# A change to a kernel

A Trainium2 kernel in Tile. Each change is traced through the code before it is run; then its result is given, and at the end why.

## The inputs

From the reference program:

~~~python
D_MODEL = 1024
BATCH = 1
SEQ = 512
DEPTH = 2
N_MIXERS = 2
CHUNK = 64
RMS_EPS = 1e-6
RWKV_HEAD = 64
RWKV_HEADS = D_MODEL // RWKV_HEAD
DECAY_LORA = max(32, int(round(1.8 * D_MODEL ** 0.5 / 32)) * 32)
A_LORA = max(32, int(round(1.8 * D_MODEL ** 0.5 / 32)) * 32)
GATE_LORA = max(32, int(round(0.6 * D_MODEL ** 0.8 / 32)) * 32)
GN_EPS = 64e-5
N_SHIFT_MIX = 6
SGU_BLOCK = 128
D_SGU = D_MODEL
SGU_GROUPS = 8
SGU_GROUP_DIM = D_SGU // SGU_GROUPS
LN_EPS = 1e-5
D_FF = -(-8 * D_MODEL // (3 * 256)) * 256
N_A = (DEPTH + 1) // N_MIXERS + (0 if N_MIXERS == 2 else 0)
N_B = DEPTH // N_MIXERS
kernel_name = "rwkv7_sgu_interleaved_sandwich_trunk"
_drawn_inputs = setup_inputs
def setup_inputs(seed: int = 0) -> dict:
    key = jax.random.key(seed)
    ks = jax.random.split(key, 32)
    D = D_MODEL
    nrm = lambda k, shape, scale: jax.random.normal(k, shape, jnp.float32) * scale
    return {
        "x": nrm(ks[0], (BATCH, SEQ, D), 1.0),
        "norm_gains": 1.0 + nrm(ks[1], (DEPTH, 4, D), 0.1),
        "rwkv_mix": jax.random.uniform(ks[2], (N_A, N_SHIFT_MIX, D), jnp.float32),
        "rwkv_w_rkv": nrm(ks[3], (N_A, 3, D, D), D ** -0.5),
        "rwkv_w0": jax.random.uniform(ks[4], (N_A, D), jnp.float32, -6.5, -1.5),
        "rwkv_w1": nrm(ks[5], (N_A, D, DECAY_LORA), D ** -0.5),
        "rwkv_w2": nrm(ks[6], (N_A, DECAY_LORA, D), 0.5 * DECAY_LORA ** -0.5),
        "rwkv_a0": nrm(ks[7], (N_A, D), 0.1),
        "rwkv_a1": nrm(ks[8], (N_A, D, A_LORA), D ** -0.5),
        "rwkv_a2": nrm(ks[9], (N_A, A_LORA, D), 0.5 * A_LORA ** -0.5),
        "rwkv_g1": nrm(ks[10], (N_A, D, GATE_LORA), D ** -0.5),
        "rwkv_g2": nrm(ks[11], (N_A, GATE_LORA, D), GATE_LORA ** -0.5),
        "rwkv_k_k": 0.85 + nrm(ks[12], (N_A, D), 0.05),
        "rwkv_k_a": 1.0 + nrm(ks[13], (N_A, D), 0.05),
        "rwkv_r_k": -0.04 + nrm(ks[14], (N_A, RWKV_HEADS, RWKV_HEAD), 0.02),
        "rwkv_gn_w": 1.0 + nrm(ks[15], (N_A, D), 0.1),
        "rwkv_gn_b": nrm(ks[16], (N_A, D), 0.02),
        "rwkv_w_o": nrm(ks[17], (N_A, D, D), D ** -0.5),
        "sgu_w_in": nrm(ks[18], (N_B, D, 2 * D_SGU), D ** -0.5),
        "sgu_b_in": nrm(ks[19], (N_B, 2 * D_SGU), 0.02),
        "sgu_ln_w": 1.0 + nrm(ks[20], (N_B, D_SGU), 0.1),
        "sgu_ln_b": nrm(ks[21], (N_B, D_SGU), 0.02),
        "sgu_ws": nrm(ks[22], (N_B, SGU_GROUPS, SGU_BLOCK, SGU_BLOCK), SGU_BLOCK ** -0.5),
        "sgu_bs": 1.0 + nrm(ks[23], (N_B, SGU_GROUPS, SGU_BLOCK), 0.1),
        "sgu_w_out": nrm(ks[24], (N_B, D_SGU, D), D_SGU ** -0.5),
        "ffn_w_gate": nrm(ks[25], (DEPTH, D, D_FF), D ** -0.5),
        "ffn_w_up": nrm(ks[26], (DEPTH, D, D_FF), D ** -0.5),
        "ffn_w_down": nrm(ks[27], (DEPTH, D_FF, D), D_FF ** -0.5),
    }
def setup_inputs(seed=0):
    import zlib
    import numpy as np
    out = dict(_drawn_inputs(seed))
    spreads = {}
    factors = {'rwkv_w1': 3.001,
     'rwkv_w2': 2.974,
     'rwkv_gn_b': 2.967,
     'sgu_b_in': 4.129,
     'sgu_ln_b': 7.808}
    for name, (base, spread) in spreads.items():
        noise = np.random.default_rng([zlib.crc32(name.encode()), seed]).standard_normal(out[name].shape)
        drawn = base * np.exp(spread * noise) if base else spread * noise
        out[name] = __import__('jax').numpy.asarray(drawn.astype(out[name].dtype))
    for name, factor in factors.items():
        out[name] = (out[name] * factor).astype(out[name].dtype)
    return out
~~~

## The kernel

This version passes the check below. Parts that the changes do not touch are left out, as marked.

~~~python
from contextlib import ExitStack
import concourse.bass as bass
import concourse.tile as tile
from concourse import mybir
from concourse.masks import make_identity
F32 = mybir.dt.float32
F32R = mybir.dt.float32r
I32 = mybir.dt.int32
AF = mybir.ActivationFunctionType
ALU = mybir.AluOpType
P = 128
T = 512
D = 1024
KT = D // P
TT = T // P
H2 = 8
C = 64
NC = T // C
DFF = 2816
NJ = DFF // P
RMS_EPS = 1e-6
GN_EPS = 64e-5
LN_EPS = 1e-5
LN_HALF = -0.6931471805599453
BANKS_RWKV = dict(pa=(0,), pl=(1, 2), pt=(3, 4), pb=(5, 6), pe=(0, 7, 3, 4), us=(0,), yp=(7,), mp=(5,), pf=(6,),
                  h0=(1, 3, 5, 7), h1=(2, 4, 0, 6), tr=(1, 2))
BANKS = dict(pa=(3, 4, 0, 7), pb=(1, 2, 5, 6), h0=(1, 2, 5, 6), h1=(3, 4, 0, 7), tr=(1, 2, 5, 6))
SLOTS = 17
E2 = 7
PLAN = "P0 E0 P1 E1 P2 E2 P3 E3 X0 F0 B0 F1 V0 V1 V2 V3 B1 S0 F2 S1 F3 N0 B2 N1 B3 S2 N2 S3 N3".split()
XV = "xxxessss"
XSLOTS = 13
LAG = 2
DECAY = 0.5 * 0.6065306597126334
class Norm:
    def __init__(self, trunk, col):
        self.k, self.col = trunk, col
        self.hT, self.xts, self.y = [], [], []
    def step(self, tt, xt):
        k, nc = self.k, self.k.nc
        if not self.hT:
            self.hT = [k.slot([P, 2, T], F32R, "hT") for _ in range(KT)]
        self.xts.append(xt)
        tok = slice(tt * P, (tt + 1) * P)
        gain = lambda kt: k.vec[self.col][:, kt:kt + 1]
        for srcs in k.rows_T(xt, lambda n: k.bank("tr", n)):
            for kt, src in srcs:
                nc.scalar.activation(self.hT[kt][:, 0, tok], src, AF.Copy, scale=gain(kt))
            for kt, src in srcs:
                nc.vector.scalar_tensor_tensor(self.hT[kt][:, 1, tok], src, gain(kt), self.hT[kt][:, 0, tok].bitcast(F32),
                                               op0=ALU.mult, op1=ALU.subtract)
    def finish(self):
        k = self.k
        junk = k.sm.tile([P, D], F32, name="hn", tag="hn", bufs=2)
        for xt in self.xts:
            s = [k.sumsq(xt[:, c:c + 512], junk[:, c:c + 512]) for c in (0, 512)]
            y = k.sm.tile([P, 1], F32, name="y2", tag="y2", bufs=8)
            self.y.append(k.rsqrt1(s[1], k.part(s[0], 1.0 / D, RMS_EPS), 1.0 / D, y))
    def row(self):
        k, nc = self.k, self.k.nc
        t = k.sm.tile([P, D], F32, name="hn", tag="hn", bufs=2)
        yb, dg = t[:, 0:T], t[:, T:2 * T]
        pt = k.bank("tr", "yb")
        for tt in range(TT):
            nc.gpsimd.tensor_scalar(dg[:, tt * P:(tt + 1) * P], k.ident, self.y[tt][:, 0:1], None, op0=ALU.mult)
        nc.tensor.matmul(pt, k.ones, dg, start=True, stop=True)
        nc.scalar.copy(yb, pt)
        return yb
class Trunk:
    def __init__(self, ctx, tc, ins, out):
        self.ctx, self.tc, self.nc = ctx, tc, tc.nc
        self.i = ins
        self.out = out
        nc = tc.nc
        ep = ctx.enter_context
        self.const = ep(tc.tile_pool(name="const", bufs=1))
        self.wp = ep(tc.tile_pool(name="wp", bufs=2))
        self.xp = ep(tc.tile_pool(name="xp", bufs=TT))
        self.f0p = ep(tc.tile_pool(name="f0p", bufs=2))
        self.gp = ep(tc.tile_pool(name="gp", bufs=2))
        self.sm = ep(tc.tile_pool(name="sm", bufs=4))
        self.sp = ep(tc.tile_pool(name="sp", bufs=1))
        self.wx, self.nw = None, 0
        self.side = nc.vector
        self.ps = ep(tc.tile_pool(name="ps", bufs=1, space=bass.MemoryType.PSUM))
        self.tags, self.turn = BANKS_RWKV, {}
        self.ident = self.const.tile([P, P], F32, name="ident")
        make_identity(nc, self.ident)
        self.ones = self.const.tile([P, P], F32, name="ones")
        nc.gpsimd.memset(self.ones, 1.0)
        nc.scalar.activation(self.small("rr"), self.ones[:, 0:1], AF.Sqrt)
    def bank(self, tag, name):
        use = self.tags[tag]
        n = self.turn.get(use, 0)
        self.turn[use] = n + 1
        return self.ps.tile([P, 512], F32, name=name, tag=f"b{use[n % len(use)]}", bufs=1)
    def pa(self, name="pa"):
        return self.bank("pa", name)
    def pb(self, name="pb"):
        return self.bank("pb", name)
    def accs(self, half):
        return [self.bank("h1" if half else "h0", "acc") for _ in range(TT)]
    def slot(self, shape, dt, name, tag="s"):
        if tag == "x":
            return self.sx.tile(shape, dt, name=name, tag="x", bufs=XSLOTS)
        return self.sp.tile(shape, dt, name=name, tag="s", bufs=SLOTS)
    def split(self, hi, lo, src):
        self.nc.scalar.copy(hi, src)
        self.nc.vector.tensor_tensor(lo, src, hi.bitcast(F32), op=ALU.subtract)
    def weight(self, src, pool=False, spare=None):
        nc = self.nc
        shape = [P] + list(src.shape[1:])
        raw = self.wp.tile(shape, F32, name="wraw", tag="wraw", bufs=2)
        nc.sync.dma_start(out=raw, in_=src)
        self.nw += 1
        wp = self.wx if self.wx and self.nw % 2 else self.wp
        if spare:
            hi, lo = (spare(n, shape, F32R) for n in ("whi", "wlo"))
        else:
            hi = wp.tile(shape, F32R, name="whi", tag="whi", bufs=2)
            lo = wp.tile(shape, F32R, name="wlo", tag="wlo", bufs=2)
        if pool:
            nc.scalar.copy(hi, raw)
            nc.gpsimd.tensor_tensor(lo, raw, hi.bitcast(F32), op=ALU.subtract)
        else:
            self.split(hi, lo, raw)
        return hi, lo
    def mm3(self, out, lhs, rhs, start, stop):
        mm = self.nc.tensor.matmul
        mm(out, lhs[0], rhs[0], start=start, stop=False)
        mm(out, lhs[0], rhs[1], start=False, stop=False)
        mm(out, lhs[1], rhs[0], start=False, stop=stop)
    def rsqrt(self, ss, n, scale, eps):
        nc, sm = self.nc, self.sm
        v = nc.vector
        a = sm.tile([P, n], F32, name="nr_a", tag="nr_a")
        v.tensor_scalar(a, ss, scale, eps, op0=ALU.mult, op1=ALU.add)
        h = sm.tile([P, n], I32, name="nr_h", tag="nr_h")
        v.tensor_scalar(h, a.bitcast(I32), 1, None, op0=ALU.arith_shift_right)
        y = sm.tile([P, n], F32, name="nr_y", tag="nr_y")
        v.tensor_scalar(y.bitcast(I32), h, -1.0, float(0x5F3759DF), op0=ALU.mult, op1=ALU.add)
        t = sm.tile([P, n], F32, name="nr_t", tag="nr_t")
        for _ in range(3):
            v.tensor_tensor(t, y, y, op=ALU.mult)
            v.scalar_tensor_tensor(t, t, -0.5, a, op0=ALU.mult, op1=ALU.mult)
            v.scalar_tensor_tensor(y, t, 1.5, y, op0=ALU.add, op1=ALU.mult)
        return y
    def bcast_row(self, row):
        t = self.gp.tile([P, D], F32, name="gain", tag="gain", bufs=2)
        self.nc.gpsimd.dma_start(out=t, in_=row.partition_broadcast(P))
        return t
    def small(self, name):
        return self.sm.tile([P, 1], F32, name=name, tag=name, bufs=6 if name in ("rc", "rh") else 4)
    def sumsq(self, src, junk):
        s = self.small("ss")
        self.nc.scalar.activation(junk, src, AF.Square, accum_out=s)
        return s
    def part(self, s, scale, eps):
        g = self.side
        c, h = self.small("rc"), self.small("rh")
        g.tensor_scalar(c, s, scale, eps, op0=ALU.mult, op1=ALU.add)
        g.tensor_scalar(h, s, -0.5 * scale, -0.5 * eps, op0=ALU.mult, op1=ALU.add)
        return c, h
    def rsqrt1(self, s, part, scale, y=None):
        nc, v = self.nc, self.nc.vector
        c, h = part
        r, m, t = (self.small(n) for n in ("rr", "rm", "rt"))
        y = self.small("ry") if y is None else y
        nc.scalar.activation(r, s, AF.Sqrt, scale=scale, bias=c[:, 0:1])
        self.side.tensor_scalar(m, s, -0.5 * scale, h[:, 0:1], op0=ALU.mult, op1=ALU.add)
        v.reciprocal(r, r)
        v.scalar_tensor_tensor(t, r, m[:, 0:1], r, op0=ALU.mult, op1=ALU.mult)
        v.scalar_tensor_tensor(y, t, 1.5, r, op0=ALU.add, op1=ALU.mult)
        return y
    def rows_T(self, xt, bank):
        for q in range(2):
            pt = bank("ptr")
            for j in range(4):
                kt = q * 4 + j
                self.nc.tensor.transpose(pt[:, j * P:(j + 1) * P], xt[:, kt * P:(kt + 1) * P], self.ident)
            yield [(q * 4 + j, pt[:, j * P:(j + 1) * P]) for j in range(4)]
    def prenorm(self, col):
        return Norm(self, col)
    def start_x(self, xts, norm):
        for tt in range(TT):
            norm.step(tt, xts[tt])
        norm.finish()
    def out_proj(self, acts, wrows, nk, row, xts, store=None, tail=3, norm=None, spare=None):
        nc = self.nc
        v = nc.vector
        gain = self.bcast_row(row)
        nu = nk // 2
        cols = [slice(0, 512), slice(512, 1024)]
        late = (1, 1) if spare else (0, tail)
        accs, f0, part = [None, None], [], []
        def mms(half, k, tt, w):
            tok = slice(tt * P, (tt + 1) * P)
            hi, lo = acts(k)
            self.mm3(accs[half][tt], (hi[:, tok], lo[:, tok]), w, k == 0, k == nk - 1)
        def unit(half, u):
            own = spare if half and u < nu - late[1] else None
            hi, lo = self.weight(wrows(u)[:, :, cols[half]], spare=own)
            return [(2 * u + j, (hi[:, j, :], lo[:, j, :])) for j in range(2)]
        def first(half):
            accs[half] = self.accs(half)
            for u in range(nu - late[half]):
                for k, w in unit(half, u):
                    for tt in range(TT):
                        mms(half, k, tt, w)
        def post0(tt, junk):
            acc = accs[0][tt]
            s = self.sumsq(acc, junk)
            if tt % 2 == 0:
                f0.append(self.f0p.tile([P, 2, 512], F32, name="f0", tag="f0", bufs=2))
            v.tensor_tensor(f0[-1][:, tt % 2, :], acc, gain[:, cols[0]], op=ALU.mult)
            part.append(self.part(s, 1.0 / D, RMS_EPS))
            if tt == (0 if spare else TT - 1):
                nc.scalar.activation(junk[:, 0:1], part[tt][0], AF.Sqrt)
        def post1(tt, hn):
            acc, lo, hi = accs[1][tt], hn[:, 0:512], hn[:, 512:1024]
            s = self.sumsq(acc, lo)
            v.tensor_tensor(hi, acc, gain[:, cols[1]], op=ALU.mult)
            y = self.rsqrt1(s, part[tt], 1.0 / D)
            for f, c in ((f0[tt // 2][:, tt % 2, :], cols[0]), (hi, cols[1])):
                v.scalar_tensor_tensor(xts[tt][:, c], f, y[:, 0:1], xts[tt][:, c], op0=ALU.mult, op1=ALU.add)
                if store is not None and tt == TT - 1:
                    nc.sync.dma_start(out=store[tt * P:(tt + 1) * P, c], in_=xts[tt][:, c])
            if store is not None and tt < TT - 1:
                nc.sync.dma_start(out=store[tt * P:(tt + 1) * P, :], in_=xts[tt])
        hn_tile = lambda: self.sm.tile([P, D], F32, name="hn", tag="hn", bufs=2)
# ... lines 231 to 236 left out
        for tt in range(TT):
            for half in range(2):
                for k, w in ends[half]:
                    mms(half, k, tt, w)
            if norm and tt >= LAG:
                norm.step(tt - LAG, xts[tt - LAG])
            hn = hn_tile()
            if spare:
                post0(tt, hn[:, 512:1024])
            post1(tt, hn)
        if norm:
            for tt in range(TT - LAG, TT):
                norm.step(tt, xts[tt])
            norm.finish()
    def ffn(self, li, xts, norm, store=None, nxt=None):
        nc = self.nc
        gains = self.i["norm_gains"]
        wg = self.i["ffn_w_gate"][li].rearrange("(kt p) n -> p kt n", p=P)
        wu = self.i["ffn_w_up"][li].rearrange("(kt p) n -> p kt n", p=P)
        wd = self.i["ffn_w_down"][li].rearrange("(u j p) n -> u p j n", p=P, j=2)
        acts = []
        hT, yb = norm.hT, None
        def products(j, ws, acc, a, b):
            for w, ps in zip(ws, acc):
                for kt in range(KT):
                    self.mm3(ps[:, a:b], (w[0][:, kt, :], w[1][:, kt, :]), (hT[kt][:, 0, a:b], hT[kt][:, 1, a:b]),
                             kt == 0, kt == KT - 1)
        first = []
        for j in range(NJ):
            if not first:
                for n in range(j, j + 1):
                    cols = slice(n * P, (n + 1) * P)
                    first.append(([self.weight(w[:, :, cols], pool=n < 2) for w in (wg, wu)],
                                  [self.pa("gu") for _ in range(2)]))
                halves = ((0, 256), (256, 512)) if j < 2 else ((0, 512),)
                for a, b in halves:
                    for ws, acc in first:
                        products(j, ws, acc, a, b)
            pp = first.pop(0)[1]
            sg = self.fp.tile([P, T], F32, name="sg", tag="sg", bufs=1)
            yb = norm.row() if yb is None else yb
            nc.vector.tensor_tensor(sg, pp[0], yb, op=ALU.mult)
            nc.scalar.activation(sg, sg, AF.Silu)
            nc.vector.tensor_tensor(sg, sg, pp[1], op=ALU.mult)
            nc.gpsimd.tensor_tensor(sg, sg, yb, op=ALU.mult)
            act = self.slot([P, 2, T], F32R, "act", "x" if j < XSLOTS else "s")
            self.split(act[:, 0, :], act[:, 1, :], sg)
            acts.append(act)
        self.out_proj(lambda k: (acts[k][:, 0, :], acts[k][:, 1, :]), lambda u: wd[u], NJ, gains[li, 3], xts, store, norm=nxt)
    def load_features(self):
        nc, i = self.nc, self.i
        col = lambda t: t.rearrange("(k p) -> k p", p=P)
        groups = [[("gains", i["norm_gains"].rearrange("l n (k p) -> (l n k) p", p=P), 8 * KT),
                   ("b_in", col(i["sgu_b_in"][0, 0:D]), KT)],
                  [("mix", i["rwkv_mix"][0].rearrange("c (k p) -> (c k) p", p=P), 6 * KT)] +
                  [(n, col(i[n][0]), KT) for n in ("rwkv_w0", "rwkv_a0", "rwkv_k_k", "rwkv_k_a", "rwkv_gn_w", "rwkv_gn_b")] +
                  [("rwkv_r_k", i["rwkv_r_k"][0].rearrange("(k h) n -> k (h n)", h=2), KT)]]
        self.vec, turns = {}, []
        for n, group in enumerate(groups):
            size = sum(cnt for _, _, cnt in group)
            rows = self.slot([P, D], F32, "frows")[0:size, 0:P]
            vecT = self.const.tile([P, size], F32, name=f"vecT{n}")
            at = 0
            for name, src, cnt in group:
                nc.sync.dma_start(out=rows[at:at + cnt, :], in_=src)
                self.vec[name] = vecT[:, at:at + cnt]
                at += cnt
            turns.append((vecT, rows, size))
        for n in range(8):
            self.vec[f"g{n // 4}{n % 4}"] = self.vec["gains"][:, n * KT:(n + 1) * KT]
        def turn(n):
            vecT, rows, size = turns[n]
            pt = self.bank("pl", "vt")
            nc.tensor.transpose(pt[:, 0:size], rows, self.ident[0:size, 0:size])
            nc.vector.tensor_copy(vecT, pt[:, 0:size])
        turn(0)
        self.features = lambda: turn(1)
    def rwkv(self, x0, nxt):
        nc, i, tc = self.nc, self.i, self.tc
        v, a, g = nc.vector, nc.scalar, nc.gpsimd
        mm = nc.tensor.matmul
        with ExitStack() as ctx:
            ep = ctx.enter_context
            rp = ep(tc.tile_pool(name="rp", bufs=1))
            dp = ep(tc.tile_pool(name="dp", bufs=1, space=bass.MemoryType.DRAM))
            Vd = dp.tile([T, D], F32, name="Vd")
            sa = [dp.tile([P, 2, NC, 2, C], F32, name="sa") for _ in range(4)]
            sb = [dp.tile([P, 2, NC, 2, C], F32, name="sb") for _ in range(4)]
            od = dp.tile([KT, P, T], F32, name="od")
            def e(name, shape=(P, T), dt=F32):
                return rp.tile(list(shape), dt, name=name, tag="e", bufs=2)
            def el(name, shape=(P, T), dt=F32):
                return rp.tile(list(shape), dt, name=name, tag="el", bufs=2)
            def e2(name, shape=(P, 2, T), dt=F32):
                return rp.tile(list(shape), dt, name=name, tag="e2", bufs=E2)
            def s4(name, shape, dt=F32):
                return self.slot(shape, dt, name)
            def xslot(name, shape, dt=F32):
                return self.xp.tile(shape, dt, name=name, tag="x", bufs=TT)
            def gslot(name, shape):
                return self.gp.tile(shape, F32, name=name, tag="gain", bufs=2)
            rmask = rp.tile([P, NC, C], mybir.dt.bfloat16, name="rmask")
            g.memset(rmask, 1.0)
            g.memset(rmask[:, :, 0:1], 0.0)
            bones = rp.tile([P, P], F32, name="bones")
# ... lines 342 to 344 left out
            lnh = rp.tile([P, 1], F32, name="lnh")
            g.memset(lnh, LN_HALF)
            tiny = rp.tile([P, 2], F32, name="tiny")
            g.memset(tiny[:, 0:1], -1e-24)
            g.memset(tiny[:, 1:2], 1e-24)
            hsel = rp.tile([P, 2], F32, name="hsel")
# ... lines 351 to 353 left out
            id32 = rp.tile([P, 32], F32, name="id32")
# ... lines 355 to 357 left out
            bd = lambda name, shape: rp.tile(shape, F32, name=name, tag="bd", bufs=1)
# ... lines 359 to 380 left out
            halfb = rp.tile([P, 2, KT], F32, name="halfb")
            v.tensor_scalar(halfb[:, 0, :], self.vec["rwkv_w0"], 0.5, None, op0=ALU.mult)
            v.tensor_scalar(halfb[:, 1, :], self.vec["rwkv_a0"], -0.5, None, op0=ALU.mult)
            hka = rp.tile([P, 2, KT], F32, name="hka")
            v.tensor_scalar(hka[:, 0, :], self.vec["rwkv_k_a"], -1.0, None, op0=ALU.mult)
            v.tensor_scalar(hka[:, 1, :], self.vec["rwkv_k_a"], -1.0, 2.0, op0=ALU.mult, op1=ALU.add)
            nkk = rp.tile([P, KT], F32, name="nkk")
# ... lines 388 to 390 left out
            omix = rp.tile([P, 48], F32, name="omix")
# ... lines 392 to 394 left out
            def mixed(c, kt):
                t = e("xs")
                a.activation(t, hk(kt), AF.Copy, scale=omixv(c, kt))
                v.scalar_tensor_tensor(t, hs(kt), mixv(c, kt), t, op0=ALU.mult, op1=ALU.add)
                return t
            def mixed_split(c, where):
                r = []
                for kt in range(KT):
                    t = mixed(c, kt)
                    new = dict(x=xslot, s=s4, e=e2)[where[kt]]
                    s = new("xsp", [P, 2, T], F32R)
                    self.split(s[:, 0, :], s[:, 1, :], t)
                    r.append(s)
                return r
# ... lines 409 to 424 left out
            hid = rp.tile([P, 2, T], F32R, name="hid", tag="hid", bufs=1)
            self.split(hid[:, 0, :], hid[:, 1, :], hf)
            def feat_proj(w, xs, p):
                acc = self.bank("pl", "proj")
                hi, lo = self.weight(w.rearrange("(kt p) n -> p kt n", p=P)[:, :, p * P:(p + 1) * P])
                for kt in range(KT):
                    self.mm3(acc, (hi[:, kt, :], lo[:, kt, :]), (xs[kt][:, 0, :], xs[kt][:, 1, :]), kt == 0, kt == KT - 1)
                return acc
            def kr_proj(b):
                o = []
                for w, xs, n in ((wrkv[1], xk, "k"), (wrkv[0], xr, "r")):
                    t = e2(n)
                    for q in q2:
                        a.copy(t[:, q, :], feat_proj(w, xs, 2 * b + q))
                    o.append(t)
                return o
            sg = rp.tile([P, 2, T], F32R, name="sg")
            sgb = rp.tile([96, T], F32R, name="sgb")
# ... lines 443 to 490 left out
            def small_split(name, src_fn, b):
                raw = rp.tile([P, 2 * P], F32, name=name, tag="ss_raw", bufs=1)
                src_fn(raw, slice(b * 2 * P, (b + 1) * 2 * P))
                hi = rp.tile([P, 2 * P], F32R, name=name + "h", tag="ss_hi", bufs=2)
                lo = rp.tile([P, 2 * P], F32R, name=name + "l", tag="ss_lo", bufs=2)
                self.split(hi, lo, raw)
                return hi, lo
            def load_wa2(raw, cs):
                nc.sync.dma_start(out=raw[0:64], in_=i["rwkv_w2"][0][:, cs])
                nc.sync.dma_start(out=raw[64:128], in_=i["rwkv_a2"][0][:, cs])
            def load_g2(raw, cs):
                nc.sync.dma_start(out=raw, in_=i["rwkv_g2"][0][0:P, cs])
            flat = lambda t: t.rearrange("p q t -> p (q t)")
            full = lambda t: t.rearrange("p b r -> p (b r)")[:, 0:1024].rearrange("p (t s) -> p t s", s=32)
            diag = lambda t: t[:, :, 0:512].rearrange("p b (t s) -> p b t s", s=32)
            def early(b, k, r):
                wh, wl = small_split("wa2", load_wa2, b)
                pc = rp.tile([P, 2, NC], F32, name="pc", tag="pc", bufs=4)
                pr = lambda q: 2 * b + q
                fcs = lambda q: slice(q * P, (q + 1) * P)
                if b % 2:
                    tws = bd("tws", [P, 2, 2, T])
                    tw, ta = tws[:, 0], tws[:, 1]
                    room = lambda name: self.sm.tile([P, 2, T], F32, name=name, tag="hn", bufs=2)
                else:
                    tw, ta = (self.f0p.tile([P, 2, T], F32, name=n, tag="f0", bufs=2) for n in ("tw", "ta"))
# ... lines 517 to 564 left out
                BN = rp.tile([P, TT, 2, 2], F32, name="bn", tag="bn", bufs=4)
# ... lines 566 to 574 left out
            def upper(t, base):
                g.affine_select(out=t, in_=t, compare_op=ALU.is_ge, fill=0.0, base=base, pattern=[[0, 4], [1, C]],
                                channel_multiplier=-1)
            inv = []
            def front(b, o):
                MV, ST, BX = {}, {}, {}
# ... lines 581 to 590 left out
                LA = e2("LA", (P, 2, NC, C))
                Dm = self.f0p.tile([P, 2, 528], F32, name="Dm", tag="f0", bufs=2)
# ... lines 593 to 623 left out
            def back(b, o):
# ... lines 625 to 629 left out
                LX = e2("LX", (P, 2, 528))
# ... lines 631 to 639 left out
                for j in range(15):
                    n = 15 - j
                    tm = rp.tile([P, 2, 64], F32, name="tm", tag="tm", bufs=1)
# ... lines 643 to 646 left out
                Dt = rp.tile([P, 16, 2, 32], F32, name="Dt", tag="hid", bufs=1)
                Dn = self.sm.tile([P, 16, 2, 32], F32, name="hn", tag="hn", bufs=2)
# ... lines 649 to 714 left out
            def scan(b, o, then=None):
                MV, pc = o["MV"], o["pc"]
                Y = xslot("Y", [P, TT, 2, P])
                def new_su(c):
                    su = rp.tile([P, 2, 2, C], F32, name="su", tag="su", bufs=4)
                    vv = Vd[c * C:(c + 1) * C, 2 * b * P:2 * b * P + 2 * P].rearrange("t (q h v) -> t q h v", q=2, h=2)
                    for hd in range(2):
                        nc.sync.dma_start(out=su[64 * (1 - hd):64 * (1 - hd) + 64, :, hd, :], in_=vv[:, :, hd, :])
                        if c == 0:
                            g.memset(su[64 * hd:64 * hd + 64, :, hd, :], 0.0)
                    return su
# ... lines 726 to 755 left out
            def group_norm(Y, tts):
# ... lines 757 to 760 left out
                mu = self.sm.tile([P, n4], F32, name="mu", tag="mu", bufs=2)
# ... lines 762 to 764 left out
                sq = self.sm.tile([P, n4, C], F32, name="hn", tag="hn", bufs=2)
                a.activation(sq.rearrange("p q v -> p (q v)"), yf, AF.Square)
                va = self.sm.tile([P, n4], F32, name="va", tag="va", bufs=2)
# ... lines 768 to 770 left out
            def bonus(b, o):
                fs = slice(b * 2 * P, (b + 1) * 2 * P)
                Vn = self.sm.tile([P, TT, 2, 2, C], F32, name="hn", tag="hn", bufs=2)
# ... lines 774 to 785 left out
            def gate_weights(b):
                fs = slice(b * 2 * P, (b + 1) * 2 * P)
                gh, gl = small_split("g2", load_g2, b)
                raw = rp.tile([96, 2 * P], F32, name="g2r", tag="ss_raw", bufs=1)
                for r in (0, 32, 64):
                    nc.sync.dma_start(out=raw[r:r + 32], in_=i["rwkv_g2"][0][P:160, fs])
                gx = rp.tile([96, 2 * P], F32R, name="g2x", tag="g2x", bufs=1)
                a.copy(gx, raw)
                v.tensor_tensor(gx[32:64], raw[32:64], gx[32:64].bitcast(F32), op=ALU.subtract)
                return gh, gl, gx
            def gated(b, Y, q, ob, w, tts):
# ... lines 797 to 807 left out
                v.tensor_tensor(ob[:, tok], gps[:, 0:n], ob[:, tok], op=ALU.mult)
            def finish(b, o, Y):
                tts = (0, 1, 2, 3)
                group_norm(Y, tts)
                w = gate_weights(b)
                for q, ob in enumerate(bonus(b, o)):
                    gated(b, Y, q, ob, w, tts)
                    nc.sync.dma_start(out=od[2 * b + q], in_=ob)
            OB, GW = [], []
            def finish_half(b, o, Y, tts):
                group_norm(Y, tts)
                for q, ob in enumerate(OB):
                    gated(b, Y, q, ob, GW[0], tts)
# ... lines 821 to 823 left out
            for n in PLAN:
# ... lines 825 to 846 left out
                else:
                    finish(b, ops[b], Y[b])
            oT = {}
            def acts(k):
                if k not in oT:
                    if k < 6 and k % 2 == 0:
                        oraw = s4("oraw", [P, 2, T])
                        nc.sync.dma_start(out=oraw, in_=od[k:k + 2].rearrange("q p t -> p q t"))
                        oT["raw"] = [oraw[:, 0, :], oraw[:, 1, :]]
                    oT[k] = s4("oT", [P, 2, T], F32R)
                    src = OB[k - 6] if k >= 6 else oT["raw"][k % 2]
                    for tok in (slice(0, 256), slice(256, 512)) if k >= 6 else (slice(0, 512),):
                        self.split(oT[k][:, 0, tok], oT[k][:, 1, tok], src[:, tok])
                return oT[k][:, 0, :], oT[k][:, 1, :]
            xts = [self.xp.tile([P, D], F32, name="x", tag="x", bufs=TT) for _ in range(TT)]
            for t in range(TT):
                nc.sync.dma_start(out=xts[t], in_=i["x"][0, t * P:(t + 1) * P, :])
            wo = i["rwkv_w_o"][0].rearrange("(u j p) n -> u p j n", p=P, j=2)
            norm = self.prenorm("g02") if nxt else None
            self.out_proj(acts, lambda u: wo[u], KT, i["norm_gains"][0, 1], xts, norm=norm, spare=e2)
            return xts, norm
    def sgu(self, xts, norm, nxt):
        nc, i = self.nc, self.i
        v, a, g = nc.vector, nc.scalar, nc.gpsimd
        mm = nc.tensor.matmul
        w_in = i["sgu_w_in"][0]
        hT = norm.hT
        wsr = self.slot([P, 8, P], F32, "wsr", "x")
        nc.gpsimd.dma_start(out=wsr, in_=i["sgu_ws"][0].rearrange("g i j -> i g j"))
        g.memset(wsr[0:64, :, 64:128], 0.0)
        wsT = self.slot([P, 8, P], F32, "wsT", "x")
        for q in range(2):
            pt = self.pa("wst")
            for j in range(4):
                nc.tensor.transpose(pt[:, j * P:(j + 1) * P], wsr[:, q * 4 + j, :], self.ident)
            a.copy(wsT[:, q * 4:q * 4 + 4, :].rearrange("p g i -> p (g i)"), pt)
        bv = self.bcast_row(i["sgu_b_in"][0, D:2 * D])
        vt = [self.slot([P, D], F32, "vt", "x") for _ in range(TT)]
        sums = [[], []]
        for half in range(2):
# ... lines 887 to 897 left out
            for tt in range(TT):
                v.scalar_tensor_tensor(vt[tt][:, hc], acc[tt], norm.y[tt][:, 0:1], bv[:, hc], op0=ALU.mult, op1=ALU.add)
                s = self.sm.tile([P, 1], F32, name="vs", tag="vs", bufs=8)
# ... lines 901 to 903 left out
        for tt in range(TT):
            mu = self.sm.tile([P, 2], F32, name="lmu", tag="lmu")
            v.tensor_tensor(mu[:, 0:1], sums[0][tt], sums[1][tt], op=ALU.add)
            v.tensor_scalar(mu[:, 1:2], mu[:, 0:1], -1.0 / D, None, op0=ALU.mult)
            junk = self.sm.tile([P, D], F32, name="hn", tag="hn", bufs=2)
# ... lines 909 to 911 left out
            v.scalar_tensor_tensor(vt[tt], vt[tt], mu[:, 1:2], lw, op0=ALU.add, op1=ALU.mult)
            v.scalar_tensor_tensor(vt[tt], vt[tt], rs[:, 0:1], lb, op0=ALU.mult, op1=ALU.add)
        yb = norm.row()
        uT = [self.slot([P, 2, T], F32, "uT", "x") for _ in range(4)]
        for m in range(KT):
            hi, lo = self.weight(w_in.rearrange("(kt p) n -> p kt n", p=P)[:, :, m * P:(m + 1) * P])
            acc = self.pa("u")
            for kt in range(KT):
                self.mm3(acc, (hi[:, kt, :], lo[:, kt, :]), (hT[kt][:, 0, :], hT[kt][:, 1, :]), kt == 0, kt == KT - 1)
            u = uT[m // 2][:, m % 2, :]
            v.tensor_tensor(u, acc, yb, op=ALU.mult)
            a.activation(u, u, AF.Gelu, bias=self.vec["b_in"][:, m:m + 1])
        bs = self.bcast_row(i["sgu_bs"][0].rearrange("g i -> (g i)"))
        acts = []
        for m in range(8):
            acc = self.pa("s")
            for tt in range(TT):
                mm(acc[:, tt * P:(tt + 1) * P], vt[tt][:, m * P:(m + 1) * P], wsT[:, m, :], start=True, stop=True)
            t = self.fp.tile([P, T], F32, name="sg", tag="sg", bufs=1)
            v.tensor_tensor(t.rearrange("p (b i) -> p b i", i=P), acc.rearrange("p (b i) -> p b i", i=P),
                            bs[:, m * P:(m + 1) * P].unsqueeze(1).broadcast_to([P, TT, P]), op=ALU.add)
            v.tensor_tensor(t, t, uT[m // 2][:, m % 2, :], op=ALU.mult)
            act = self.slot([P, 2, T], F32R, "act", "x" if m < 3 else "s")
            self.split(act[:, 0, :], act[:, 1, :], t)
            acts.append(act)
        wo = i["sgu_w_out"][0].rearrange("(u j p) n -> u p j n", p=P, j=2)
        self.out_proj(lambda k: (acts[k][:, 0, :], acts[k][:, 1, :]), lambda u: wo[u], KT, i["norm_gains"][1, 1], xts, tail=2, norm=nxt)
def build(tc, ins, out, only=None):
    with ExitStack() as ctx:
        k = Trunk(ctx, tc, ins, out)
        nc = tc.nc
        xts = [k.xp.tile([P, D], F32, name="x", tag="x", bufs=TT) for t in range(TT)]
        for t in range(TT):
            nc.sync.dma_start(out=xts[t], in_=ins["x"][0, t * P:(t + 1) * P, :])
        k.load_features()
        norm = None
        if only in (None, "rwkv"):
            xts, norm = k.rwkv(xts, only is None)
        if only != "rwkv":
            k.tags = BANKS
            k.fp = ctx.enter_context(tc.tile_pool(name="fp", bufs=1))
            k.wx = ctx.enter_context(tc.tile_pool(name="wx", bufs=2))
            k.sx = ctx.enter_context(tc.tile_pool(name="sx", bufs=1))
        def begin(col, norm):
            if norm is None:
                norm = k.prenorm(col)
                k.start_x(xts, norm)
            return norm
        if only in (None, "ffn"):
            nxt = k.prenorm("g10") if only is None else None
            k.ffn(0, xts, begin("g02", norm), out[0] if only else None, nxt)
            norm = nxt
        if only in (None, "sgu"):
            nxt = k.prenorm("g12") if only is None else None
            k.sgu(xts, begin("g10", norm), nxt)
            norm = nxt
        if only is None:
            k.ffn(1, xts, norm, out[0])
        elif only != "ffn":
            for t in range(TT):
                nc.sync.dma_start(out=out[0, t * P:(t + 1) * P, :], in_=xts[t])
_INS = ["x", "norm_gains", "rwkv_mix", "rwkv_w_rkv", "rwkv_w0", "rwkv_w1", "rwkv_w2", "rwkv_a0", "rwkv_a1", "rwkv_a2",
        "rwkv_g1", "rwkv_g2", "rwkv_k_k", "rwkv_k_a", "rwkv_r_k", "rwkv_gn_w", "rwkv_gn_b", "rwkv_w_o",
        "sgu_w_in", "sgu_b_in", "sgu_ln_w", "sgu_ln_b", "sgu_ws", "sgu_bs", "sgu_w_out",
        "ffn_w_gate", "ffn_w_up", "ffn_w_down"]
_OUTS = [((1, 512, 1024), "float32")]
def kernel(**inputs):
    import numpy as np
    import concourse.bacc as bacc
    from concourse.bass_utils import run_bass_kernel_spmd
    nc = bacc.Bacc("TRN2", target_bir_lowering=False, num_devices=1)
    arrays, ins = {}, {}
    for name in _INS:
        arr = np.ascontiguousarray(inputs[name])
        arrays[f"in_{name}_dram"] = arr
        ins[name] = nc.dram_tensor(f"in_{name}_dram", arr.shape, mybir.dt.from_np(arr.dtype), kind="ExternalInput").ap()
    outs = [nc.dram_tensor(f"out_{n}_dram", shape, mybir.dt.from_np(np.dtype(dt)), kind="ExternalOutput").ap()
            for n, (shape, dt) in enumerate(_OUTS)]
    with tile.TileContext(nc, schedule_with_timeline_sim=True) as tc:
        build(tc, ins, outs[0])
# ... lines 992 to 994 left out
~~~

## The check

Each version is built for the chip and then run in the instruction-level simulator with its race detector on. The run must end, and the outputs must be finite and agree with the reference within bounds. A version can fail by a data race, a semaphore race, a deadlock, NaN or inf, wrong values, a read of memory that it has not written, or a refusal by the build. The simulator fills memory that was never written with NaN and refuses most reads of bytes that still belong to an earlier tile. Tile gives a tile its slot at its first write; tiles of one tag take their slots in the order in which the code first writes them, while other ready work may be reordered; a deadlock over slots is found when the kernel is built.

## Change 1, to the kernel above

~~~diff
--- before.py
+++ after.py
@@ -24,7 +24,9 @@
 LN_HALF = -0.6931471805599453
 BANKS_RWKV = dict(pa=(0,), pl=(1, 2), pt=(3, 4), pb=(5, 6), pe=(0, 7, 3, 4), us=(0,), yp=(7,), mp=(5,), pf=(6,),
                   h0=(1, 3, 5, 7), h1=(2, 4, 0, 6), tr=(1, 2))
-BANKS = dict(pa=(3, 4, 0, 7), pb=(1, 2, 5, 6), h0=(1, 2, 5, 6), h1=(3, 4, 0, 7), tr=(1, 2, 5, 6))
+BANKS_F0 = dict(tr=(1, 2), R=(3, 4), Q=(5, 0), Z=(7, 6), h0=(1, 2, 4, 0), h1=(3, 5, 7, 6))
+BANKS_SGU = dict(tr=(1, 2), pa=(3, 5, 7, 6), h0=(1, 2, 4, 0), h1=(3, 5, 7, 6))
+BANKS_F1 = dict(tr=(1, 2), R=(4, 0), Q=(3, 5), Z=(7, 6), h0=(1, 2, 0, 5), h1=(4, 3, 7, 6))
 SLOTS = 17
 E2 = 7
 PLAN = "P0 E0 P1 E1 P2 E2 P3 E3 X0 F0 B0 F1 V0 V1 V2 V3 B1 S0 F2 S1 F3 N0 B2 N1 B3 S2 N2 S3 N3".split()
@@ -66,6 +68,52 @@
         nc.tensor.matmul(pt, k.ones, dg, start=True, stop=True)
         nc.scalar.copy(yb, pt)
         return yb
+class Mixed:
+    def __init__(self, trunk, row):
+        self.k, self.row = trunk, row
+        self.raw, self.b = {}, {}
+    def split(self, name, src, tag):
+        k = self.k
+        hi, lo = (k.slot([P, 4, 256], F32R, "bc", tag) for _ in range(2))
+        k.split(hi, lo, src)
+        self.b[name] = (hi, lo)
+    def step(self, tt, xt):
+        k, nc = self.k, self.k.nc
+        v = nc.vector
+        l = tt // 2
+        if tt == 0:
+            self.gain = k.bcast_row(self.row)
+        if tt % 2 == 0:
+            for j in range(2):
+                self.raw[j, l] = k.slot([P, 4, 256], F32, "braw")
+        t = k.sm.tile([P, D], F32, name="hn", tag="hn", bufs=2)
+        s = [k.sumsq(xt[:, c:c + 512], t[:, c:c + 512]) for c in (0, 512)]
+        y = k.rsqrt1(s[1], k.part(s[0], 1.0 / D, RMS_EPS), 1.0 / D)
+        v.scalar_tensor_tensor(t, xt, y[:, 0:1], self.gain, op0=ALU.mult, op1=ALU.mult)
+        for j in range(2):
+            pt = k.bank("tr", "ptr")
+            for n in range(4):
+                kt = 4 * j + n
+                nc.tensor.transpose(pt[:, n * P:(n + 1) * P], t[:, kt * P:(kt + 1) * P], k.ident)
+            nc.scalar.copy(self.raw[j, l][:, :, (tt % 2) * P:(tt % 2 + 1) * P], pt.rearrange("p (n t) -> p n t", n=4))
+        if tt == 1:
+            self.split(1, self.raw[0, 0], "s")
+            self.split(2, self.raw[1, 0], "s")
+    def finish(self):
+        pass
+    def combine(self):
+        k, v = self.k, self.k.nc.vector
+        b11, b21, b12, b22 = (self.raw[p] for p in ((0, 0), (1, 0), (0, 1), (1, 1)))
+        t1, t2 = (k.slot([P, 4, 256], F32, "tsum", "x") for _ in range(2))
+        v.tensor_tensor(t1, b11, b12, op=ALU.subtract)
+        self.split(5, t1, "x")
+        v.tensor_tensor(b12, b22, b12, op=ALU.subtract)
+        v.scalar_tensor_tensor(t2, b12, -1.0, b11, op0=ALU.mult, op1=ALU.subtract)
+        self.split(6, t2, "x")
+        self.split(7, b12, "x")
+        self.split(3, b22, "x")
+        v.scalar_tensor_tensor(b21, t2, -1.0, b21, op0=ALU.mult, op1=ALU.subtract)
+        self.split(4, b21, "x")
 class Trunk:
     def __init__(self, ctx, tc, ins, out):
         self.ctx, self.tc, self.nc = ctx, tc, tc.nc
@@ -125,11 +173,12 @@
         else:
             self.split(hi, lo, raw)
         return hi, lo
-    def mm3(self, out, lhs, rhs, start, stop):
-        mm = self.nc.tensor.matmul
-        mm(out, lhs[0], rhs[0], start=start, stop=False)
-        mm(out, lhs[0], rhs[1], start=False, stop=False)
-        mm(out, lhs[1], rhs[0], start=False, stop=stop)
+    def mm3(self, out, lhs, rhs, start, stop, resumed=False):
+        def mm(l, r, start, stop):
+            self.nc.tensor.matmul(out, l, r, start=start, stop=stop, skip_group_check=resumed)
+        mm(lhs[0], rhs[0], start, False)
+        mm(lhs[0], rhs[1], False, False)
+        mm(lhs[1], rhs[0], False, stop)
     def rsqrt(self, ss, n, scale, eps):
         nc, sm = self.nc, self.sm
         v = nc.vector
@@ -181,10 +230,6 @@
             yield [(q * 4 + j, pt[:, j * P:(j + 1) * P]) for j in range(4)]
     def prenorm(self, col):
         return Norm(self, col)
-    def start_x(self, xts, norm):
-        for tt in range(TT):
-            norm.step(tt, xts[tt])
-        norm.finish()
     def out_proj(self, acts, wrows, nk, row, xts, store=None, tail=3, norm=None, spare=None):
         nc = self.nc
         v = nc.vector
@@ -250,39 +295,103 @@
             norm.finish()
     def ffn(self, li, xts, norm, store=None, nxt=None):
         nc = self.nc
+        v, a = nc.vector, nc.scalar
         gains = self.i["norm_gains"]
-        wg = self.i["ffn_w_gate"][li].rearrange("(kt p) n -> p kt n", p=P)
-        wu = self.i["ffn_w_up"][li].rearrange("(kt p) n -> p kt n", p=P)
+        wgu = [self.i[n][li].rearrange("(kt p) n -> p kt n", p=P) for n in ("ffn_w_gate", "ffn_w_up")]
         wd = self.i["ffn_w_down"][li].rearrange("(u j p) n -> u p j n", p=P, j=2)
-        acts = []
-        hT, yb = norm.hT, None
-        def products(j, ws, acc, a, b):
-            for w, ps in zip(ws, acc):
-                for kt in range(KT):
-                    self.mm3(ps[:, a:b], (w[0][:, kt, :], w[1][:, kt, :]), (hT[kt][:, 0, a:b], hT[kt][:, 1, a:b]),
-                             kt == 0, kt == KT - 1)
-        first = []
-        for j in range(NJ):
-            if not first:
-                for n in range(j, j + 1):
-                    cols = slice(n * P, (n + 1) * P)
-                    first.append(([self.weight(w[:, :, cols], pool=n < 2) for w in (wg, wu)],
-                                  [self.pa("gu") for _ in range(2)]))
-                halves = ((0, 256), (256, 512)) if j < 2 else ((0, 512),)
-                for a, b in halves:
-                    for ws, acc in first:
-                        products(j, ws, acc, a, b)
-            pp = first.pop(0)[1]
-            sg = self.fp.tile([P, T], F32, name="sg", tag="sg", bufs=1)
-            yb = norm.row() if yb is None else yb
-            nc.vector.tensor_tensor(sg, pp[0], yb, op=ALU.mult)
-            nc.scalar.activation(sg, sg, AF.Silu)
-            nc.vector.tensor_tensor(sg, sg, pp[1], op=ALU.mult)
-            nc.gpsimd.tensor_tensor(sg, sg, yb, op=ALU.mult)
-            act = self.slot([P, 2, T], F32R, "act", "x" if j < XSLOTS else "s")
-            self.split(act[:, 0, :], act[:, 1, :], sg)
-            acts.append(act)
-        self.out_proj(lambda k: (acts[k][:, 0, :], acts[k][:, 1, :]), lambda u: wd[u], NJ, gains[li, 3], xts, store, norm=nxt)
+        b = norm.b
+        acts, pairs, loads, seeded = [], {}, [0], []
+        g, u = slice(0, 256), slice(256, 512)
+        def quad(n, j, f):
+            pool, tag = ((self.wp, "wraw"), (self.f0p, "f0"), (self.gp, "gain"))[loads[0] % 3]
+            loads[0] += 1
+            t = pool.tile([P, 2, 4, P], F32, name="wq", tag=tag, bufs=2)
+            for m, w in enumerate(wgu):
+                nc.sync.dma_start(out=t[:, m], in_=w[:, 4 * j:4 * j + 4, (2 * n + f) * P:(2 * n + f + 1) * P])
+            return t
+        def product(ps, name, src, start=False):
+            self.nw += 1
+            wp = self.wx if self.nw % 2 else self.wp
+            hi, lo = (wp.tile([P, 2, 4, P], F32R, name=t, tag=t, bufs=2) for t in ("whi", "wlo"))
+            self.split(hi, lo, src)
+            bh, bl = b[name]
+            for m in range(2):
+                for kt in range(4):
+                    self.mm3(ps[:, 256 * m:256 * m + 256], (hi[:, m, kt], lo[:, m, kt]), (bh[:, kt], bl[:, kt]),
+                             start and m == 0 and kt == 0, m == 1 and kt == 3, True)
+        def wsum(x, y, out=None):
+            s = self.slot([P, 2, 4, P], F32, "wsum", "x") if out is None else out
+            v.tensor_tensor(s, x, y, op=ALU.add)
+            return s
+        def p1(n):
+            o = pairs[n] = dict(act=self.slot([P, 2, T], F32, "act"))
+            acts.append(o["act"])
+            o["a11"] = quad(n, 0, 0)
+            o["R"] = self.bank("R", "R")
+            product(o["R"], 1, o["a11"], True)
+            if len(seeded) < 2:
+                q = self.bank("Q", "Q")
+                seeded.append(q)
+                bh = b[1][0]
+                nc.tensor.matmul(q, bh[:, 0, 0:P], bh[:, 0:2].rearrange("p k t -> p (k t)"), start=True, stop=True)
+            o["Q"] = seeded[n % 2]
+            a.copy(o["Q"], o["R"])
+        def gate(dst, src, sign=1.0):
+            sg = self.fp.tile([P, 256], F32, name="sg", tag="sg", bufs=2)
+            a.activation(sg, src[:, g], AF.Silu, scale=sign)
+            if sign == 1.0:
+                v.tensor_tensor(dst, sg, src[:, u], op=ALU.mult)
+            else:
+                v.scalar_tensor_tensor(dst, src[:, u], sign, sg, op0=ALU.mult, op1=ALU.mult)
+        def p2(n):
+            o = pairs[n]
+            o["a12"] = quad(n, 1, 0)
+            product(o["R"], 2, o["a12"])
+            gate(o["act"][:, 0, g], o["R"])
+        def p5(n):
+            o = pairs[n]
+            o["a21"], o["a22"] = quad(n, 0, 1), quad(n, 1, 1)
+            o["s"] = wsum(o["a21"], o["a22"])
+            o["Z"] = self.bank("Z", "Z")
+            product(o["Z"], 5, o["s"], True)
+            o["t"] = self.sm.tile([P, 2, T], F32, name="hn", tag="hn", bufs=2)
+            a.copy(o["t"][:, 0], o["Z"])
+        def p6(n):
+            o = pairs[n]
+            wsum(o["s"], o["a11"], o["s"])
+            product(o["Q"], 6, o["s"])
+            a.copy(o["t"][:, 1], o["Q"])
+        def p7(n):
+            o = pairs[n]
+            product(o["Q"], 7, wsum(o["a11"], o["a21"]))
+            o["cc"] = self.slot([P, 2, T], F32, "cc")
+            v.scalar_tensor_tensor(o["cc"][:, 1], o["Q"], -1.0, o["t"][:, 0], op0=ALU.mult, op1=ALU.subtract)
+        def p3(n):
+            o = pairs[n]
+            wsum(o["s"], o["a12"], o["s"])
+            product(o["Z"], 3, o["s"])
+            cc = o["cc"]
+            v.tensor_tensor(cc[:, 0], o["Z"], o["t"][:, 1], op=ALU.add)
+            a.activation(cc[:, :, g], cc[:, :, g], AF.Silu)
+            v.tensor_tensor(o["act"][:, :, u], cc[:, :, g], cc[:, :, u], op=ALU.mult)
+        def p4(n):
+            o = pairs[n]
+            product(o["Q"], 4, o["a22"])
+            gate(o["act"][:, 1, g], o["Q"], -1.0)
+        for n in range(2):
+            p1(n)
+            p2(n)
+        norm.combine()
+        for n in range(NJ // 2):
+            for p in (p5, p6, p7, p3, p4) if n < 2 else (p1, p5, p6, p2, p7, p3, p4):
+                p(n)
+        halves = {}
+        def down(k):
+            if k not in halves:
+                t = halves[k] = self.slot([P, 2, T], F32R, "actw", "x" if k < XSLOTS else "s")
+                self.split(t[:, 0], t[:, 1], acts[k // 2][:, k % 2])
+            return halves[k][:, 0], halves[k][:, 1]
+        self.out_proj(down, lambda u: wd[u], NJ, gains[li, 3], xts, store, norm=nxt)
     def load_features(self):
         nc, i = self.nc, self.i
         col = lambda t: t.rearrange("(k p) -> k p", p=P)
@@ -311,7 +420,7 @@
             nc.vector.tensor_copy(vecT, pt[:, 0:size])
         turn(0)
         self.features = lambda: turn(1)
-    def rwkv(self, x0, nxt):
+    def rwkv(self, x0):
         nc, i, tc = self.nc, self.i, self.tc
         v, a, g = nc.vector, nc.scalar, nc.gpsimd
         mm = nc.tensor.matmul
@@ -862,7 +971,7 @@
             for t in range(TT):
                 nc.sync.dma_start(out=xts[t], in_=i["x"][0, t * P:(t + 1) * P, :])
             wo = i["rwkv_w_o"][0].rearrange("(u j p) n -> u p j n", p=P, j=2)
-            norm = self.prenorm("g02") if nxt else None
+            norm = Mixed(self, i["norm_gains"][0, 2])
             self.out_proj(acts, lambda u: wo[u], KT, i["norm_gains"][0, 1], xts, norm=norm, spare=e2)
             return xts, norm
     def sgu(self, xts, norm, nxt):
@@ -927,7 +1036,7 @@
             acc = self.pa("s")
             for tt in range(TT):
                 mm(acc[:, tt * P:(tt + 1) * P], vt[tt][:, m * P:(m + 1) * P], wsT[:, m, :], start=True, stop=True)
-            t = self.fp.tile([P, T], F32, name="sg", tag="sg", bufs=1)
+            t = self.sm.tile([P, T], F32, name="hn", tag="hn", bufs=2)
             v.tensor_tensor(t.rearrange("p (b i) -> p b i", i=P), acc.rearrange("p (b i) -> p b i", i=P),
                             bs[:, m * P:(m + 1) * P].unsqueeze(1).broadcast_to([P, TT, P]), op=ALU.add)
             v.tensor_tensor(t, t, uT[m // 2][:, m % 2, :], op=ALU.mult)
@@ -936,7 +1045,7 @@
             acts.append(act)
         wo = i["sgu_w_out"][0].rearrange("(u j p) n -> u p j n", p=P, j=2)
         self.out_proj(lambda k: (acts[k][:, 0, :], acts[k][:, 1, :]), lambda u: wo[u], KT, i["norm_gains"][1, 1], xts, tail=2, norm=nxt)
-def build(tc, ins, out, only=None):
+def build(tc, ins, out):
     with ExitStack() as ctx:
         k = Trunk(ctx, tc, ins, out)
         nc = tc.nc
@@ -944,32 +1053,18 @@
         for t in range(TT):
             nc.sync.dma_start(out=xts[t], in_=ins["x"][0, t * P:(t + 1) * P, :])
         k.load_features()
-        norm = None
-        if only in (None, "rwkv"):
-            xts, norm = k.rwkv(xts, only is None)
-        if only != "rwkv":
-            k.tags = BANKS
-            k.fp = ctx.enter_context(tc.tile_pool(name="fp", bufs=1))
-            k.wx = ctx.enter_context(tc.tile_pool(name="wx", bufs=2))
-            k.sx = ctx.enter_context(tc.tile_pool(name="sx", bufs=1))
-        def begin(col, norm):
-            if norm is None:
-                norm = k.prenorm(col)
-                k.start_x(xts, norm)
-            return norm
-        if only in (None, "ffn"):
-            nxt = k.prenorm("g10") if only is None else None
-            k.ffn(0, xts, begin("g02", norm), out[0] if only else None, nxt)
-            norm = nxt
-        if only in (None, "sgu"):
-            nxt = k.prenorm("g12") if only is None else None
-            k.sgu(xts, begin("g10", norm), nxt)
-            norm = nxt
-        if only is None:
-            k.ffn(1, xts, norm, out[0])
-        elif only != "ffn":
-            for t in range(TT):
-                nc.sync.dma_start(out=out[0, t * P:(t + 1) * P, :], in_=xts[t])
+        xts, norm = k.rwkv(xts)
+        k.fp = ctx.enter_context(tc.tile_pool(name="fp", bufs=1))
+        k.wx = ctx.enter_context(tc.tile_pool(name="wx", bufs=2))
+        k.sx = ctx.enter_context(tc.tile_pool(name="sx", bufs=1))
+        k.tags = BANKS_F0
+        nxt = k.prenorm("g10")
+        k.ffn(0, xts, norm, nxt=nxt)
+        k.tags = BANKS_SGU
+        norm = Mixed(k, ins["norm_gains"][1, 2])
+        k.sgu(xts, nxt, norm)
+        k.tags = BANKS_F1
+        k.ffn(1, xts, norm, store=out[0])
 _INS = ["x", "norm_gains", "rwkv_mix", "rwkv_w_rkv", "rwkv_w0", "rwkv_w1", "rwkv_w2", "rwkv_a0", "rwkv_a1", "rwkv_a2",
         "rwkv_g1", "rwkv_g2", "rwkv_k_k", "rwkv_k_a", "rwkv_r_k", "rwkv_gn_w", "rwkv_gn_b", "rwkv_w_o",
         "sgu_w_in", "sgu_b_in", "sgu_ln_w", "sgu_ln_b", "sgu_ws", "sgu_bs", "sgu_w_out",
~~~

### Trace

1. Hunks in order.
 - `BANKS` becomes `BANKS_F0`, `BANKS_SGU` and `BANKS_F1`, with new tags R, Q, Z and no `pb`.
 - `class Mixed` is new. It uses tags "s", "x", "hn", "gain" and bank "tr".
 - `mm3` gains `skip_group_check=resumed`.
 - `start_x` goes.
 - `ffn` becomes seven block products per pair of feature tiles. It uses PSUM R/Q/Z, weights in "wraw"/"f0"/"gain", and sums in "x".
 - `rwkv` loses `nxt` and makes a `Mixed`.
 - The `sgu` tile `t` moves from "sg" to "hn".
 - `build` loses `only` and sets the tags per stage.

2. Algebra. `quad(n, j, f)` takes input half j and feature tile 2n+f, so a12 is `quad(n,1,0)` and a21 is `quad(n,0,1)`. `raw[j,l]` is input half j and token half l. `combine` yields b5 = b11−b12, b7 = b22−b12, b6 = −(b7+b11), b3 = b22 and b4 = (b7+b11)−b21.
 Is `wsum(o["s"], o["a11"], o["s"])` a wrong sign, since the usual scheme has a21+a22−a11? With the second weight row negated, S1 = −(a21+a22), and S2 = −(a21+a22+a11) multiplies T2 = b7+b11. The product s·b6 equals S2·T2, and s·b5 equals S1·T1. S3 = a11+a21 matches p7, and S4 = a12+s matches p3.
 - Q after p6 is P1+P6, and after p7 it is U3. `cc[:,1]` = −U3−P5, the un-negated C22.
 - `cc[:,0]` = P5+P3+U2 = C12.
 - Q + a22·b4 = −C21. `gate(..., -1.0)` takes Silu(−Q) and multiplies by −Q's up half, which is right.
 - R = a11·b11 + a12·b21 = C11.
 The signs are consistent.

3. In-place order in `combine`. `b12` is overwritten after t1 has read it. t2 and split 7 want the difference. `b21` is overwritten last, and its original was split as b2 at `tt == 1`. b11 stays intact. No operand is clobbered early.

4. PSUM bits. `product(R, 1, a11, True)` sets start only at m=0, kt=0. The PSUM page of the Trainium skill says this clears the whole bank's bits and that a later matmul without it overwrites where a bit is clear. Columns 256..511 are therefore overwritten first and then added to. p2 and p3 resume with bits set, so they add.
 Q is the suspicious one: `a.copy(o["Q"], o["R"])` is a ScalarE seed, and the same page says such writes leave the bits alone, so a nonzero seed is lost where a bit is clear. Before it, the matmul `q, bh[:,0,0:P], bh[:,0:2]...` with start writes 128 partitions × 512 columns, setting every bit. Does anything clear them later? Banks 5 and 0 in F0 (3 and 5 in F1) are used by no other tag until `h0`/`h1` in `out_proj`, and Q products never start. For n=2 the copy reuses q0 with bits still set, and n=10 likewise. The seed survives in all 11 pairs.

5. Order on Q. Pair 0 uses q0 and pair 1 uses q1. p1(2) rewrites q0 after p4(0)'s gate read it, and both touch one tile, so Tile orders the write after the read. R (3,4) and Z (7,6) alternate, each dead two pairs later. In F1 the (7,6) turn continues from 11, so Z starts at bank 6, harmlessly. The bank sets R, Q, Z and tr are disjoint in both stages.

6. Operand legality. `v.tensor_tensor(cc[:,0], Z, t[:,1])`, p7's op and both gates each have one PSUM input. The ScalarE PSUM write is fp32. GpSimd has no new PSUM operand. `whi` is [P,2,4,128], giving lhsT [128,128] against rhs [128,256] into 256 columns: a legal matmul inside one bank.

7. "s" slots (17 of 4 KiB).
 - rwkv tail: 8 oT + 4 braw + 4 split = 16, where 8 hT stood before.
 - FFN at n=10: 4 splits (b1, b2) + 11 acts + cc = 16.
 - Down: k 0..12 go to "x". At k=13 acts 6..10 remain, so at most 5+9 = 14. By the norm steps every fp32 act is split and freed, giving at most 9 + 8 hT = 17, which fits.
 - sgu tail: 5 acts + 8 = 13.
 First writes follow use order (act2 by p2 before cc2 by p7).

8. "x" slots (13). In `combine`, t1 dies after split 5 and t2 after b4's sum, so ten b halves remain. `o["s"]` plus p7's sum make 12. At down the ten and the sums are finished, so 13 "actw" fit. No cycle appears.

9. Weight buffers, two per tag. Loads run wraw, f0, gain in turn. Load 0 a11_0 and load 3 a12_1 take wraw. Load 6, a21_1, needs a third, and a11_0's last read is in p7(0), earlier. Load 7 in f0 waits for a12_0 (p3(0)) or a21_0 (p7(0)). Load 8, a11_2 in gain, finds a22_0 done at p4(0). At n=3, loads 12..15 hit wraw, f0, gain, wraw after pair 2 has finished. Each pair's first and fourth loads share a tag with two slots. The waits point only backwards.

10. "gain" and "hn" in the tails. `out_proj`'s gain plus `Mixed.gain` is two. Whether rwkv keeps other tiles there is in left-out lines, but those would be read before step 0. `Mixed.step` finishes with its hn tile before `hn_tile()`. In sgu, `yb` holds one hn until u's last m, and `t` follows it. The small tag "rc" holds four parts plus the step's one, of six.

11. First reads. raw[j,l] is filled for both token tiles: step 1 fills columns 128..255 before split 1 and 2, and step 3 fills l=1 before `combine`. act receives [:,0,g], [:,1,g] and [:,:,u] before `down`. t's two halves are written by p5 and p6. `k.sx` and `k.wx` exist before F0. "sg" is now 2×1 KiB instead of 1×2 KiB, so space does not grow.

12. Banks in tails. In rwkv step 0 comes at tt=2, after the accumulators on banks 1 and 2 (tt=0) are read. In F0 and SGU, `h0` = (1,2,4,0) starts at bank 1 each time (turn 0, then a multiple of four if left-out lines use it by fours), and without `spare` the half-0 accumulators need only post0. In F1 there is no norm.

13. `pb` is absent from `BANKS_SGU`. Lines 887–897 of sgu allocate `acc` and are left out; the printed sgu calls only `pa`, so this cannot be decided there. `nxt` is likewise gone from rwkv, and no printed line besides the replaced one reads it.

14. Weighing. No printed line fails. The riskiest access is the accumulation onto the ScalarE-seeded Q, closed by the full-bank seed matmul in `p1` and the reservation of those banks. The residual doubts are a left-out use of `pb` and the 17 slots. The forecast is a pass.

Verdict before the run: it passes the check (chance of passing: 79 in 100).

### Result

The version passed the check. It also gave the right result on a Trainium2 chip.

## Why change 1 passed

A near version deadlocked:

~~~text
DeadlockException: Deadlock detected!
Tile sg_5797 (needed by I-5798, InstActivation from kernel.py::338) is waiting for a slot of tag 'sg' (without tag= or offset=, a tile's tag is its name) of pool 'fp' (bufs=1); all of that tag's slots are held by sg_5727.
Tile wq_6617 (needed by I-6618, InstDMACopy from kernel.py::309) is waiting for a slot of tag 'f0' of pool 'f0p' (bufs=2); all of that tag's slots are held by wq_6190, wq_6419.
Tile wq_6654 (needed by I-6655, InstDMACopy from kernel.py::309) is waiting for a slot of tag 'wraw' of pool 'wp' (bufs=2); all of that tag's slots are held by wq_6385, wq_6488.
[cut]
~~~

From that version to this one (the hunks that bear on the fault; 3 others are left out):

~~~diff
--- before.py
+++ after.py
@@ -329,11 +330,13 @@
             o["R"] = self.bank("R", "R")
             product(o["R"], 1, o["a11"], True)
-            q = o["Q"] = self.bank("Q", "Q")
             if len(seeded) < 2:
+                q = self.bank("Q", "Q")
                 seeded.append(q)
                 bh = b[1][0]
                 nc.tensor.matmul(q, bh[:, 0, 0:P], bh[:, 0:2].rearrange("p k t -> p (k t)"), start=True, stop=True)
-            a.copy(q, o["R"])
-        def gate(dst, src, sg, sign=1.0):
+            o["Q"] = seeded[n % 2]
+            a.copy(o["Q"], o["R"])
+        def gate(dst, src, sign=1.0):
+            sg = self.fp.tile([P, 256], F32, name="sg", tag="sg", bufs=2)
             a.activation(sg, src[:, g], AF.Silu, scale=sign)
             if sign == 1.0:
@@ -345,6 +348,5 @@
             o["a12"] = quad(n, 1, 0)
             product(o["R"], 2, o["a12"])
-            o["sg"] = self.fp.tile([P, 2, 256], F32, name="sg", tag="sg", bufs=1)
-            gate(o["act"][:, 0, g], o["R"], o["sg"][:, 0])
+            gate(o["act"][:, 0, g], o["R"])
         def p5(n):
             o = pairs[n]
@@ -376,5 +378,5 @@
             o = pairs[n]
             product(o["Q"], 4, o["a22"])
-            gate(o["act"][:, 1, g], o["Q"], o["sg"][:, 1], -1.0)
+            gate(o["act"][:, 1, g], o["Q"], -1.0)
         for n in range(2):
             p1(n)
~~~

The easiest place to break was the schedule's opening. `for n in range(2):` runs `p1(n)` and `p2(n)` for both pairs before any `p4`. A gate scratch tile kept from `p2` to `p4` would therefore be alive for two pairs at once.

This version makes it inside `gate`: `sg = self.fp.tile([P, 256], F32, name="sg", tag="sg", bufs=2)`. It is written by the Silu, read by the next VectorE instruction and then done, so no `sg` outlives its own gate.

The near version made `o["sg"]`, [P, 2, 256] with `bufs=1`, in `p2`, and used half 1 only in `p4`. Pair 0's tile held the sole slot until `p4(0)`, while `p2(1)`, earlier in code order, needed it. The message says this: `sg_5797`, needed by an activation, waits while `sg_5727` holds all of 'sg'; likely pairs 1 and 0. The `f0` and `wraw` waits are likely consequences: their holders are freed only by later sums and products. By the printed code, `p4(0)` cannot run ahead: its product writes the Q that `p7(0)` must first read into `cc`. `cc` and `act` share tag "s", so pair 0's `cc` is first written only after pair 1's `act`, whose first write is the gate in `p2(1)`. That gate waits for `sg`, which closes the circle.

The deciding rule, one live tile per slot until its last use, comes from the message and the tag's `bufs`.

Values hold because one start matmul sets every bit in each Q bank and `seeded[n % 2]` reuses those banks. The PSUM page of the Trainium skill says ScalarE writes leave the bits alone.

The trace in hindsight. The forecast was right. Step 4 decided the values, and steps 7 to 9 the slots: at most 17 of "s", 12 then 13 of "x", and two slots per weight tag all recount correctly. One sentence of step 9 is false as written: "Each pair's first and fourth loads share a tag" holds only from pair 2 on. Pair 0 makes loads 0, 1, 4 and 5 (wraw, f0, f0, gain) and pair 1 makes loads 2, 3, 6 and 7 (gain, wraw, wraw, f0), so there the second and third share one. No pair puts more than two loads in a tag, so the step's conclusion stands.

There is a gap: step 11 noted only the size of "sg" (2×1 KiB against 1×2 KiB), and no step followed how long an `sg` tile lives, which is what the near version broke by keeping it from `p2` to `p4`.

Steps 10, 12 and 13 leaned on left-out lines. The pass settles `pb`'s absence from `BANKS_SGU` and that 17 slots are enough.

To carry over. When a software-pipelined loop starts several items before finishing the first, follow each scratch tile from first write to last read and compare the number alive at once with its tag's `bufs`. Do this for small scratch tags as well as for the large ones.
